# A change to a kernel

A Trainium2 kernel in raw Bass. Each change is traced through the code before it is run; then its result is given, and at the end why.

## The inputs

From the reference program:

~~~python
D_MODEL = 1024
BATCH = 1
SEQ = 1024
DEPTH = 2
N_HEADS_A = 8
HEAD_DIM_A = 64
ROT_DIM = HEAD_DIM_A // 4
ROPE_THETA = 500000.0
DILATED_BRANCHES = ((128, 1), (512, 4), (2048, 16))
N_HEADS_B = 4
DV_B = 128
DK_B = DV_B // 2
GATE_RANK = 16
GATE_TAU = 16.0
GLA_CHUNK = 64
D_SGU = D_MODEL
N_GROUPS_C = 8
GROUP_C = D_SGU // N_GROUPS_C
SGU_CHUNK = 128
D_FF = 2816
CONV_W = 3
A_WIDTH = N_HEADS_A * HEAD_DIM_A
B_QK = N_HEADS_B * DK_B
B_V = N_HEADS_B * DV_B
AB_SPLITS = (A_WIDTH, A_WIDTH, A_WIDTH, B_QK, B_QK, B_V, B_V, GATE_RANK)
W_IN_AB = 3 * A_WIDTH + 2 * B_QK + 2 * B_V + GATE_RANK
NEG = -1e30
EPS = 1e-6
kernel_name = 'hybrid_dilated_gla_sgu_convffn'
_drawn_inputs = setup_inputs
def setup_inputs(seed: int = 0) -> dict:
    key = jax.random.key(seed)
    ks = jax.random.split(key, 24)
    f32 = jnp.float32
    n_even = (DEPTH + 1) // 2
    n_odd = DEPTH // 2
    out_scale = (2 * DEPTH) ** -0.5
    def normal(k, shape, scale):
        return jax.random.normal(k, shape, f32) * scale
    def gain(k, shape):
        return 1.0 + 0.02 * jax.random.normal(k, shape, f32)
    x = normal(ks[0], (BATCH, SEQ, D_MODEL), 1.0)
    positions = (jnp.arange(SEQ, dtype=jnp.int32)[None, :]
                 + jax.random.randint(ks[1], (BATCH, 1), 0, 4096, dtype=jnp.int32))
    return {
        'x': x,
        'positions': positions,
        'norm_mix': gain(ks[2], (DEPTH, D_MODEL)),
        'norm_ffn': gain(ks[3], (DEPTH, D_MODEL)),
        'w_in_ab': normal(ks[4], (n_even, D_MODEL, W_IN_AB), D_MODEL ** -0.5),
        'w_gate_up': normal(ks[5], (n_even, GATE_RANK, B_QK), GATE_RANK ** -0.5),
        'b_gate_up': normal(ks[6], (n_even, B_QK), 0.1),
        'g_out_b': gain(ks[7], (n_even, DV_B)),
        'w_out_ab': normal(ks[8], (n_even, D_MODEL, D_MODEL), D_MODEL ** -0.5 * out_scale),
        'w_in_c': normal(ks[9], (n_odd, D_MODEL, 2 * D_SGU), D_MODEL ** -0.5),
        'g_sgu': gain(ks[10], (n_odd, D_SGU)),
        'w_spatial': normal(ks[11], (n_odd, N_GROUPS_C, SGU_CHUNK, SGU_CHUNK), SGU_CHUNK ** -0.5),
        'b_spatial': 1.0 + normal(ks[12], (n_odd, N_GROUPS_C, SGU_CHUNK), 0.05),
        'w_out_c': normal(ks[13], (n_odd, D_SGU, D_MODEL), D_SGU ** -0.5 * out_scale),
        'w_up': normal(ks[14], (DEPTH, D_MODEL, 2 * D_FF), D_MODEL ** -0.5),
        'conv_w': normal(ks[15], (DEPTH, CONV_W, 2 * D_FF), CONV_W ** -0.5),
        'conv_b': normal(ks[16], (DEPTH, 2 * D_FF), 0.01),
        'w_down': normal(ks[17], (DEPTH, D_FF, D_MODEL), D_FF ** -0.5 * out_scale),
        'norm_final': gain(ks[18], (D_MODEL,)),
    }
def setup_inputs(seed=0):
    import zlib
    import numpy as np
    out = dict(_drawn_inputs(seed))
    spreads = {}
    factors = {'norm_mix': 4.26,
     'norm_ffn': 5.096,
     'b_gate_up': 5.397,
     'g_out_b': 8.0,
     'g_sgu': 8.0,
     'b_spatial': 3.925,
     'conv_b': 8.0,
     'norm_final': 2.896}
    for name, (base, spread) in spreads.items():
        noise = np.random.default_rng([zlib.crc32(name.encode()), seed]).standard_normal(out[name].shape)
        drawn = base * np.exp(spread * noise) if base else spread * noise
        out[name] = jnp.asarray(drawn.astype(out[name].dtype))
    for name, factor in factors.items():
        out[name] = (out[name] * factor).astype(out[name].dtype)
    return out
~~~

## The kernel

This version passes the check below. Parts that the changes do not touch are left out, as marked.

~~~python
from contextlib import ExitStack
import numpy as np
import concourse.bass as bass
from concourse import mybir
F32 = mybir.dt.float32
F32R = mybir.dt.float32r
I32 = mybir.dt.int32
U32 = mybir.dt.uint32
ALU = mybir.AluOpType
ACT = mybir.ActivationFunctionType
P = 128
D = 1024
S = 1024
HALF = 512
KT = D // P
ST = S // P
NHP = 4
NBP = 2
CH = 64
NCH = S // CH
FT = 2816 // P
NBLK = FT // 2
ROT = 16
THETA = 500000.0
EPS = 1e-6
A_SCALE = 0.125
# ... lines 27 to 42 left out
def constant_arrays():
# ... lines 44 to 51 left out
    half = ROT // 2
# ... lines 53 to 62 left out
def build(nc, xT, pos, consts, logmul, gains, wgu, bgu, wgl, w_in, w_out, w_u, w_v, w_outc, wsT, bsp,
          w_up, w_dn, conv, outT):
    with ExitStack() as ctx:
        arena = -(-nc.sbuf_base // 64) * 64
        def sb(name, kb, shape, dt=F32):
            return nc.alloc_sbuf_tensor_at(name, shape, dt, offset=arena + int(kb * 1024))
        def sem(name):
            return ctx.enter_context(nc.semaphore(name))
        act_hi = sb("act_hi", 0, [P, KT, S], F32R)
        act_lo = sb("act_lo", 32, [P, KT, S], F32R)
        w_hi = sb("w_hi", 64, [P, 4, 1024], F32R)
        w_lo = sb("w_lo", 80, [P, 4, 1024], F32R)
        w_raw = sb("w_raw", 96, [P, 2, 1024])
        x = sb("x", 104, [P, KT, S])
        rstd = sb("rstd", 168, [P, S])
# ... lines 78 to 83 left out
        tiny = sb("tiny", 204.5, [P, 64])
# ... lines 85 to 89 left out
        oT = sb("oT", 136, [P, KT, S])
        vs = sb("vs", 136, [P, KT, ST, P])
# ... lines 92 to 94 left out
        ropeC = sb("ropeC", 184, [P, S])
        ropeS = sb("ropeS", 188, [P, S])
        lmul = sb("lmul", 192, [P, S])
        glT = sb("glT", 196, [P, S])
        scr = [104 + 4 * i for i in range(8)]
        b_k, b_q = sb("b_k", scr[0], [P, S]), sb("b_q", scr[1], [P, S])
        b_cum, b_e = sb("b_cum", scr[2], [P, S]), sb("b_e", scr[3], [P, S])
        b_kd, b_qe = sb("b_kd", scr[4], [P, S]), sb("b_qe", scr[5], [P, S])
        b_vn = sb("b_vn", scr[6], [P, ST, 2 * P])
        b_la = sb("b_la", 72, [P, ST, P])
        b_kdn = sb("b_kdn", 76, [P, ST, P])
# ... lines 106 to 109 left out
        b_v = sb("b_v", 180, [P, S])
        wgu_sb = sb("wgu_sb", 205, [P, 256])
        wgl_raw = sb("wgl_raw", 206, [P, KT * 16])
# ... lines 113 to 123 stand in the diff
        ps = ctx.enter_context(nc.psum_tensor("ps", [P, 8, HALF], F32))
        def slot2(r):
            b = 2 * (r % 4)
            return ps[:, b:b + 2, :].rearrange("p b n -> p (b n)")
# ... lines 128 to 131 left out
        s_x = [sem(f"x_loaded{k}") for k in range(KT)]
        s_wdma = [sem("w_loaded0"), sem("w_loaded1")]
        s_wsplit = sem("w_split")
        s_whi = sem("w_hi_done")
        s_proj = sem("projected")
        s_out = sem("out_stored")
        s_setup = sem("setup_done")
        class Norm:
            def __init__(self, name, col):
# ... lines 141 to 143 left out
                self.hi = sem(name + "_hi")
                self.lo = sem(name + "_lo")
                self.sum = sem(name + "_summed")
# ... lines 147 to 150 left out
        norms = [Norm("norm_a", G_MIX0), Norm("norm_f0", G_FFN0), Norm("norm_c", G_MIX1),
                 Norm("norm_f1", G_FFN1), Norm("norm_out", G_FIN)]
        N_B = 0
        N_A = N_B + 6 * NBP
        N_WO = N_A + 3 * NHP
# ... lines 156 to 158 left out
        N_CU = N_V + 8
        N_WOC = N_CU + KT
# ... lines 161 to 163 left out
        class Bsem:
            def __init__(self):
                self.ready = sem("b_result_ready")
# ... lines 167 to 173 left out
                self.state = sem("b_state")
                self.o = sem("b_out_steps")
                self.osq = sem("b_out_act")
# ... lines 177 to 183 stand in the diff
                self.k = sem("a_k_ready")
                self.q = sem("a_q_ready")
                self.s = sem("a_scores_ready")
# ... lines 187 to 196 stand in the diff
            def __init__(self, name):
                self.hi = sem(name + "_hi")
                self.lo = sem(name + "_lo")
                self.added = sem(name + "_added")
        WO, WOC = Osem("wo"), Osem("woc")
        class Fsem:
            def __init__(self, name):
# ... lines 204 to 207 left out
                self.gated = sem(name + "_gated")
# ... lines 209 to 211 left out
        class Csem:
            def __init__(self):
# ... lines 214 to 220 left out
                self.vn = sem("c_v_normed")
                self.ws = sem("c_spatial_masked")
                self.ready = sem("c_result_ready")
                self.free = sem("c_result_taken")
                self.u = sem("c_u_gelu")
                self.gated = sem("c_gated")
# ... lines 227 to 233 stand in the diff
        FFN_RESULTS = 4 * NBLK + KT * NBLK
        R_V = R_F0 + FFN_RESULTS
        R_CU = R_V + 2 * ST
        R_WOC = R_CU + KT
        R_F1 = R_WOC + KT
        block = ctx.enter_context(nc.Block())
        @block.sync
        def _(sp):
            def plain(n, src):
                if n >= 2:
                    sp.wait_ge(s_wsplit, n - 1)
                sp.dma_start(w_raw[:, n % 2, :], src).then_inc(s_wdma[n % 2], 16)
            def looped(base, per, i, t, src):
                sp.wait_ge(s_wsplit, i * per + (base + t - 1))
                sp.dma_start(w_raw[:, (base + t) % 2, :], src).then_inc(s_wdma[(base + t) % 2], 16)
# ... lines 249 to 251 left out
            for k in range(KT):
                sp.dma_start(x[:, k, :], xT[k]).then_inc(s_x[k], 16)
# ... lines 254 to 256 left out
            sp.dma_start(lmul[:], logmul).then_inc(s_tab, 16)
# ... lines 258 to 294 left out
        def _(pool):
# ... lines 296 to 328 left out
            for t in range(4):
                plain(N_V + t, t, (s_proj, R_V - KT if t < 2 else R_V))
            for t in range(4):
                plain(N_V + 4 + t, t, (C.slot, t + 1) if t < 3 else (s_proj, R_V + ST))
            for m in range(KT):
                plain(N_CU + m, m % 2, (C.slot, 4 + m) if m < 2 else (s_proj, R_CU + m - 1))
            plain(N_WOC, 0, (s_proj, R_WOC - 1))
            plain(N_WOC + 1, 1, (s_proj, R_WOC))
            with pool.Fori(0, (KT - 2) // 2) as i:
                for t in range(2):
                    looped(N_WOC + 2 + t, i, 2, t, (s_proj, i * 2 + (R_WOC + t + 1)))
# ... lines 340 to 347 stand in the diff
                out = out_of
                ins = None
                for h in range(2):
                    cols = slice(h * HALF, (h + 1) * HALF)
                    pe.matmul(out[:, cols], wh, act_hi_k[:, cols], start=first, stop=False)
                for h in range(2):
                    cols = slice(h * HALF, (h + 1) * HALF)
                    pe.matmul(out[:, cols], wh, act_lo_k[:, cols], start=False, stop=False)
                for h in range(2):
                    cols = slice(h * HALF, (h + 1) * HALF)
                    ins = pe.matmul(out[:, cols], wl, act_hi_k[:, cols], start=False, stop=last)
                return ins
            def project(out, slot, split_done, lo_sem=None):
                pe.wait_ge(s_wsplit, split_done)
                for k in range(KT):
                    if lo_sem is not None:
                        pe.wait_ge(lo_sem, k + 1)
                    ins = cross(out, act_hi[:, k, :], act_lo[:, k, :], w_hi[:, slot, k * P:(k + 1) * P],
                                w_lo[:, slot, k * P:(k + 1) * P], k, k == 0, k == KT - 1)
                ins.then_inc(s_proj, 1)
# ... lines 368 to 381 left out
            with pe.Fori(0, NBP) as i:
# ... lines 383 to 391 left out
                def proj(r, t):
                    need(r)
                    project(slot2(r), t % 2, i * 6 + (N_B + t + 1))
# ... lines 395 to 425 left out
                for g in range(4):
                    need(10 + g)
                    for c in range(4):
                        n = 4 * g + c
                        rows = slice(CH * (n % 2), CH * (n % 2) + CH)
# ... lines 431 to 436 left out
                for h in range(2):
                    need(15 + h)
                    rows = slice(64 * h, 64 * h + 64)
                    for st in range(ST):
                        cols = slice(st * P, (st + 1) * P)
                        ins = pe.matmul(slot2(15 + h)[:, cols], b_k[rows, cols], b_q[rows, cols], start=True, stop=True)
                    ins.then_inc(B.ready, 1)
                pe.wait_ge(B.state, i * 31 + 31)
                for h in range(2):
                    need(17 + h)
                    pe.wait_ge(B.free, i * 15 + (13 + h))
                    rows = slice(64 * h, 64 * h + 64)
                    out = slot2(17 + h)
                    att = b_att if h == 0 else b_cum
                    for st in range(ST):
                        pe.matmul(out[:, st * P:(st + 1) * P], b_vn[:, st, h * P:(h + 1) * P], att[:, st * P:(st + 1) * P],
                                  start=True, stop=True, skip_group_check=True)
                        for n in (2 * st, 2 * st + 1):
                            ins = pe.matmul(out[:, n * CH:(n + 1) * CH], b_st[rows, n, :], b_qe[rows, n * CH:(n + 1) * CH],
                                            start=False, stop=True, skip_group_check=True)
                    ins.then_inc(B.ready, 1)
                for h in range(2):
                    need(19 + h)
                    pe.wait_ge(B.osq, i * 6 + 3 * h + 1)
                    for c in range(2):
                        ins = pe.matmul(slot2(19 + h)[:, c * HALF:(c + 1) * HALF], ones[:], b_v[:, c * HALF:(c + 1) * HALF],
                                        start=True, stop=True)
# ... lines 464 to 535 stand in the diff
                    project(slot2(r), slot, split_done, lo_sem)
                def down(r0, par, ready_g, split_done, waits):
                    pe.wait_ge(F.glo, ready_g)
                    pe.wait_ge(s_wsplit, split_done)
                    for m in range(KT):
                        waits(r0 + m)
                        out = slot2(r0 + m)
                        for t in range(2):
                            ins = cross(out, g_hi[:, 2 * par + t, :], g_lo[:, 2 * par + t, :],
                                        w_hi[:, 2 + t, m * P:(m + 1) * P], w_lo[:, 2 + t, m * P:(m + 1) * P],
                                        m, t == 0, t == 1)
                        ins.then_inc(s_proj, 1)
# ... lines 548 to 562 left out
                last = 4 + 12 * (NBLK - 1)
# ... lines 564 to 567 left out
            def v_tile(half, st):
                n = 8 * half + st
                bank = n % 6
# ... lines 571 to 573 left out
                for k in range(KT):
                    slot, kk = k // 2, k % 2
# ... lines 576 to 579 left out
                    cols = slice(kk * HALF, (kk + 1) * HALF)
# ... lines 581 to 593 left out
            pe.wait_ge(norms[2].rstd, 1)
# ... lines 595 to 608 left out
            pe.wait_ge(C.vn, ST)
            for g in range(KT):
                r = 2 + g
                if r >= 4:
                    pe.wait_ge(C.free, r - 3)
                for n in range(ST):
                    ins = pe.matmul(slot2(r)[:, n * P:(n + 1) * P], vs[:, g, n, :], wst[:, g, :], start=True, stop=True)
# ... lines 616 to 622 stand in the diff
        @block.vector
        def _(dve):
            def carry_wait(j):
                dve.memset(carry[:, j:j + 1], 0.0)
            def norm_rstd(norm, psum):
                dve.wait_ge(norm.sum, 1)
                v, t = sq[:, 0, :], sq[:, 1, :]
                dve.tensor_scalar(v, psum, 1.0 / D, EPS, ALU.mult, ALU.add).then_inc(norm.var, 1)
                dve.wait_ge(norm.exp, 1)
                dve.scalar_tensor_tensor(t, v, -0.5, rstd[:], ALU.mult, ALU.mult).then_inc(norm.var, 1)
                dve.wait_ge(norm.var, 2)
                dve.tensor_tensor(v, t, rstd[:], ALU.mult).then_inc(norm.var, 1)
                dve.wait_ge(norm.var, 3)
                dve.scalar_tensor_tensor(rstd[:], v, 1.5, rstd[:], ALU.add, ALU.mult).then_inc(norm.rstd, 1)
            def accumulate(norm, k):
                dve.wait_ge(norm.sq, k + 1)
                if k:
                    dve.wait_ge(norm.acc, k)
                if k == 0:
                    dve.tensor_copy(acc[:], sq[:, 0, :]).then_inc(norm.acc, 1)
                else:
                    dve.tensor_tensor(acc[:], acc[:], sq[:, k % 2, :], ALU.add).then_inc(norm.acc, 1)
            def act_low(norm, k):
                dve.wait_ge(norm.hi, k + 1)
                dve.scalar_tensor_tensor(act_lo[:, k, :], x[:, k, :], gain[:, norm.col + k:norm.col + k + 1],
                                         act_hi[:, k, :].bitcast(F32), ALU.mult, ALU.subtract).then_inc(norm.lo, 1)
# ... lines 649 to 679 left out
            with dve.Fori(0, NBP) as i:
                weights = (0, 1, 3, 5, 9, 14)
                def ready(r):
# ... lines 683 to 688 left out
                def at(t, c):
                    return chunks(t)[:, :, c:c + 1].to_broadcast([P, NCH, CH])
# ... lines 691 to 727 left out
                for g in range(4):
                    ready(10 + g)
                    kv = slot2(10 + g)
                    for c in range(4):
# ... lines 732 to 735 left out
                        for h in range(2):
                            rows = slice(64 * h, 64 * h + 64)
# ... lines 738 to 757 left out
                for h in range(2):
# ... lines 759 to 762 left out
                    dve.tensor_scalar(v[:], slot2(19 + h), 1.0 / P, EPS, ALU.mult, ALU.add).then_inc(B.o, 1)
# ... lines 764 to 768 left out
                    dve.scalar_tensor_tensor(y[:], t[:], 1.5, y[:], ALU.add, ALU.mult).then_inc(B.o, 1)
                    dve.wait_ge(B.o, c0 + 4)
                    dve.scalar_tensor_tensor(t[:], o[:], gain[:, G_OUT:G_OUT + 1], y[:], ALU.mult, ALU.mult).then_inc(B.o, 1)
                    dve.wait_ge(B.o, c0 + 5)
                    dve.wait_ge(B.silu, i * 2 + (h + 1))
# ... lines 774 to 832 stand in the diff
                def up(n, r_slot, g):
                    dve.wait_ge(s_proj, n)
                    dve.tensor_tensor(fz[:, g, :], slot2(r_slot), rstd[:], ALU.mult).then_inc(F.free, 1)
                def taps(g, cid, tap0, tile):
                    dve.wait_ge(F.cid, cid)
                    c1 = cw[:, layer, bass.ds(tile, 1), 1:2].rearrange("p a b -> p (a b)")
                    c0 = cw[:, layer, bass.ds(tile, 1), 0:1].rearrange("p a b -> p (a b)")
                    dve.scalar_tensor_tensor(fc[:, g, 1:S], fz[:, g, 0:S - 1], c1, fc[:, g, 1:S],
                                             ALU.mult, ALU.add).then_inc(F.tap, 1)
                    dve.wait_ge(F.tap, tap0 + 1)
                    dve.scalar_tensor_tensor(fc[:, g, 2:S], fz[:, g, 0:S - 2], c0, fc[:, g, 2:S],
                                             ALU.mult, ALU.add).then_inc(F.tap, 1)
                def gate(tap, j, par, t):
                    dve.wait_ge(F.tap, tap)
                    dve.wait_ge(F.silu, j)
                    dve.tensor_tensor(fc[:, 1, :], fz[:, 0, :], fc[:, 1, :], ALU.mult).then_inc(F.gated, 1)
                    dve.wait_ge(F.ghi, j)
                    dve.tensor_tensor(g_lo[:, 2 * par + t, :], fc[:, 1, :], g_hi[:, 2 * par + t, :].bitcast(F32),
                                      ALU.subtract).then_inc(F.glo, 1)
                norm_rstd(norm, slot2(1))
                dve.wait_ge(norm.rstd, 1)
# ... lines 854 to 871 left out
                base = 4 + 12 * (NBLK - 1)
# ... lines 873 to 935 left out
        def _(act):
# ... lines 937 to 941 left out
            def high(norm, k):
                act.activation(act_hi[:, k, :], x[:, k, :], ACT.Copy, scale=gain[:, norm.col + k:norm.col + k + 1]
                               ).then_inc(norm.hi, 1)
            def square(norm, k):
                if k >= 2:
                    act.wait_ge(norm.acc, k - 1)
                act.activation(sq[:, k % 2, :], x[:, k, :], ACT.Square).then_inc(norm.sq, 1)
# ... lines 949 to 955 left out
            act.activation(ropeS[:], r_a[:], ACT.Sin).then_inc(s_rope_a, 1)
            act.activation(r_r[:], r_a[:], ACT.Sin, scale=0.5).then_inc(s_rope_a, 1)
            with act.Fori(0, NBP) as i:
                act.wait_ge(B.free, i * 15 + 4)
                act.activation(b_e[:], b_e[:], ACT.Exp).then_inc(B.e, 1)
                act.wait_ge(B.e, i * 6 + 1)
                act.activation(b_e[:], b_e[:], ACT.Ln, bias=1.0).then_inc(B.e, 1)
                act.wait_ge(B.dec, i * 6 + 1)
                act.activation(b_e[:], b_e[:], ACT.Exp).then_inc(B.e, 1)
                act.wait_ge(B.dec, i * 6 + 3)
                act.activation(b_v[:], b_e[:], ACT.Exp).then_inc(B.e, 1)
                act.wait_ge(B.e, i * 6 + 4)
                act.activation(b_e[:], b_e[:], ACT.Exp, scale=-1.0).then_inc(B.e, 1)
                act.activation(b_cum[:], b_cum[:], ACT.Exp).then_inc(B.e, 1)
# ... lines 970 to 972 left out
                for h in range(2):
                    act.wait_ge(B.free, i * 15 + (15 + h))
                    if h == 1:
                        act.wait_ge(B.ready, i * 15 + 14)
                    act.activation(b_v[:], (b_k if h == 0 else b_q)[:], ACT.Square).then_inc(B.osq, 1)
                    act.wait_ge(B.o, i * 14 + (2 + 6 * h + 1))
# ... lines 979 to 1038 stand in the diff
                    if cu_free is not None:
                        act.wait_ge(F.glo, cu_free)
                    act.activation(fc[:, g, :], fz[:, g, :], ACT.Identity, scale=tile_w, bias=tile_b).then_inc(F.cid, 1)
# ... lines 1042 to 1044 left out
                def g_high(j, par, t):
                    act.wait_ge(F.gated, j)
                    act.activation(g_hi[:, 2 * par + t, :], fc[:, 1, :], ACT.Copy).then_inc(F.ghi, 1)
# ... lines 1048 to 1068 left out
                base = 4 + 12 * (NBLK - 1)
                for m in range(KT):
                    act.wait_ge(F.free, base + m + 1)
# ... lines 1072 to 1077 left out
            for n in range(16):
                half, st = n // 8, n % 8
                act.wait_ge(s_proj, R_V + n + 1)
                vv = vs[:, 4 * half:4 * half + 4, st, :]
                act.activation(vv, ps[:, n % 6, :].rearrange("p (a b) -> p a b", b=P), ACT.Gelu_apprx_tanh,
                               scale=tiny[:, 20 + st:21 + st]).then_inc(C.vf, 1)
                act.wait_ge(C.vf, n + 1)
                act.activation(sq[:, 0, 0:HALF].rearrange("p (a b) -> p a b", b=P), vv, ACT.Square,
                               accum_out=tiny[:, 28 + n:29 + n]).then_inc(C.vsq, 1)
            act.wait_ge(C.t, 2)
            act.activation(tiny[:, 52:60], tiny[:, 44:52], ACT.Ln).then_inc(C.ta, 1)
            act.wait_ge(C.ta, 1)
            act.activation(tiny[:, 52:60], tiny[:, 52:60], ACT.Exp, scale=-0.5).then_inc(C.ta, 1)
# ... lines 1091 to 1097 stand in the diff
           w_spatial, b_spatial, w_out_c, w_up, conv_w, conv_b, w_down, norm_final):
    import concourse.bacc as bacc
    from concourse.bass_utils import run_bass_kernel_spmd
# ... lines 1101 to 1103 left out
    def cols(v):
# ... lines 1105 to 1143 left out
~~~

## The check

Each version is built for the chip and then run in the instruction-level simulator with its race detector on. The run must end, and the outputs must be finite and agree with the reference within bounds. A version can fail by a data race, a semaphore race, a deadlock, NaN or inf, wrong values, a read of memory that it has not written, or a refusal by the build. The simulator fills memory that was never written with NaN and refuses most reads of bytes that still belong to an earlier tile.

## Change 1, to the kernel above

~~~diff
--- before.py
+++ after.py
@@ -113,11 +113,13 @@
         wgl_hi = sb("wgl_hi", 206.5, [P, KT, 16], F32R)
         wgl_lo = sb("wgl_lo", 207, [P, KT, 16], F32R)
         a_vt = sb("a_vt", scr[0], [P, S])
-        a_vn = sb("a_vn", scr[1], [P, ST, P])
-        a_k, a_q = sb("a_k", scr[2], [P, S]), sb("a_q", scr[3], [P, S])
-        a_sh, a_t = sb("a_sh", scr[4], [P, S]), sb("a_t", scr[5], [P, S])
-        a_s = sb("a_s", scr[6], [P, 2, S])
+        a_vn = [sb("a_vn0", scr[1], [P, ST, P]), sb("a_vn1", 88, [P, ST, P])]
+        a_k = [sb("a_k0", scr[2], [P, S]), sb("a_k1", 72, [P, S])]
+        a_q = [sb("a_q0", scr[3], [P, S]), sb("a_q1", 76, [P, S])]
+        a_sh = sb("a_sh", scr[4], [P, S])
+        a_s = sb("a_s", scr[5], [P, 3, S])
         a_pt = sb("a_pt", 172, [P, 2, S])
+        a_o = sb("a_o", 180, [P, 2, P])
         pos_i = sb("pos_i", 152, [P, S], I32)
         r_a, r_n, r_r = sb("r_a", 176, [P, S]), sb("r_n", 136, [P, S]), sb("r_r", 140, [P, S])
         ident = cst[:, C_ID:C_ID + P]
@@ -177,7 +179,8 @@
         B = Bsem()
         class Asem:
             def __init__(self):
-                self.ready = sem("a_v_transposed")
+                self.half = sem("a_first_half_projected")
+                self.vt = sem("a_v_transposed")
                 self.free = sem("a_proj_taken")
                 self.vn = sem("a_v_by_position")
                 self.rope = sem("a_rope_steps")
@@ -187,10 +190,11 @@
                 self.max = sem("a_max_done")
                 self.e = sem("a_exp_done")
                 self.rl = sem("a_recip_done")
-                self.p = sem("a_probs_ready")
                 self.pt = sem("a_transposed")
                 self.ptf = sem("a_transposed_taken")
                 self.pv = sem("a_pv_done")
+                self.o = sem("a_out_scaled")
+                self.ot = sem("a_out_transposed")
                 self.of = sem("a_out_taken")
         A = Asem()
         class Osem:
@@ -227,7 +231,6 @@
         C = Csem()
         s_rope_v = sem("rope_vector_steps")
         s_rope_a = sem("rope_scalar_steps")
-        s_xr = sem("x_reloaded")
         R_A = 6 * NBP
         R_WO = R_A + 3 * NHP
         R_F0 = R_WO + KT
@@ -340,8 +343,23 @@
             ffn(N_F1, R_F1)
         def kv_col(c):
             return (c % 2) * HALF + (c // 2) * 256
-        def groups_before(u):
-            return sum(1 if v % 8 < 4 else 2 for v in range(u))
+        UNITS = 16 * NHP
+        V0, V1, T0, T1, K0, Q0, K1, Q1 = range(8)
+        def unit(U):
+            return U // 16, U % 16 // 2, U % 2
+        def groups(qt):
+            return range(0, qt + 1, 4)
+        def groups_before(U):
+            return sum(len(groups(unit(v)[1])) for v in range(U))
+        PIECES = (5, 4, 4, 3, 3, 2, 2, 2)
+        def part_step(part):
+            last = (7, 15, 16, 17, 25, 33, 41, 49)[part]
+            total = 0
+            for u in range(16):
+                total += PIECES[u // 2]
+                if last < total:
+                    return u
+        WO_ORDER = (4, 5, 6, 7, 0, 1, 2, 3)
         @block.tensor
         def _(pe):
             def cross(out_of, act_hi_k, act_lo_k, wh, wl, k, first, last):
@@ -464,72 +482,138 @@
                     ins.then_inc(B.ready, 1)
                 pe.wait_ge(B.o, i * 14 + 9)
             pe.wait_ge(B.free, 15 * NBP + 1)
-            with pe.Fori(0, NHP // 2) as i:
-                for e in range(2):
-                    def at(per, c):
-                        return i * (2 * per) + (per * e + c)
-                    def proj(t, bank):
-                        out = ps[:, bank:bank + 2, :].rearrange("p b n -> p (b n)")
-                        project(out, (N_A + 3 * e + t) % 2, i * 6 + (N_A + 3 * e + t + 1))
-                    proj(0, 0)
-                    proj(1, 2)
-                    pe.wait_ge(A.free, at(1, 1))
-                    for st in range(ST):
-                        ins = pe.transpose(slot2(2)[:, st * P:(st + 1) * P], a_vt[:, st * P:(st + 1) * P], ident)
-                    ins.then_inc(A.ready, 1)
-                    proj(2, 0)
-                    def scores(u):
-                        h, qt = u // 8, u % 8
-                        rows = slice(64 * h, 64 * h + 64)
-                        if u == 0:
-                            pe.wait_ge(A.k, at(1, 1))
-                            pe.wait_ge(A.q, at(1, 1))
-                        if u == 1:
-                            pe.wait_ge(A.vn, at(1, 1))
-                        if u >= 2:
-                            pe.wait_ge(A.max, at(16, u - 1))
-                        out = slot2(1 + u % 2)
-                        keys = (qt + 1) * P
-                        for c in range(0, keys, HALF):
-                            n = min(HALF, keys - c)
-                            ins = pe.matmul(out[:, c:c + n], a_q[rows, qt * P:(qt + 1) * P], a_k[rows, c:c + n],
-                                            start=True, stop=True)
-                        ins.then_inc(A.s, 1)
-                    scores(0)
-                    scores(1)
-                    for u in range(16):
-                        h, qt = u // 8, u % 8
-                        pe.wait_ge(A.p, at(16, u + 1))
-                        for gi, g0 in enumerate(range(0, qt + 1, 4)):
-                            g = groups_before(u) + gi
-                            if g >= 2:
-                                pe.wait_ge(A.ptf, at(24, g - 1))
-                            for kt in range(g0, min(g0 + 4, qt + 1)):
-                                ins = pe.transpose(ps[:, g % 2, (kt - g0) * P:(kt - g0 + 1) * P],
-                                                   a_s[:, u % 2, kt * P:(kt + 1) * P], ident)
-                            ins.then_inc(A.pt, 1)
-                        if u + 2 < 16:
-                            scores(u + 2)
-                        pe.wait_ge(A.ptf, at(24, groups_before(u + 1)))
-                        ob = u // 4
-                        if u % 4 == 0 and ob >= 2:
-                            pe.wait_ge(A.of, at(4, ob - 1))
-                        for kt in range(qt + 1):
-                            ins = pe.matmul(ps[64 * h:64 * h + 64, 6 + ob % 2, (qt % 4) * P:(qt % 4 + 1) * P],
-                                            a_vn[:, kt, 64 * h:64 * h + 64], a_pt[:, u % 2, kt * P:(kt + 1) * P],
-                                            start=(kt == 0), stop=(kt == qt))
-                        ins.then_inc(A.pv, 1)
-            def residual(O, base, before):
-                before()
-                for m in range(KT):
+            def half_tile(hp, t, h, bank, k):
+                n = N_A + 3 * hp + t
+                if k == 0:
+                    pe.wait_ge(s_wsplit, n + 1)
+                out, cols, wcols = ps[:, bank, :], slice(h * HALF, (h + 1) * HALF), slice(k * P, (k + 1) * P)
+                pe.matmul(out, w_hi[:, n % 2, wcols], act_hi[:, k, cols], start=(k == 0), stop=False)
+                pe.matmul(out, w_hi[:, n % 2, wcols], act_lo[:, k, cols], start=False, stop=False)
+                ins = pe.matmul(out, w_lo[:, n % 2, wcols], act_hi[:, k, cols], start=False, stop=(k == KT - 1))
+                if k == KT - 1:
+                    ins.then_inc(A.half if h == 0 else s_proj, 1)
+            def v_transposes(hp, h):
+                pe.wait_ge(A.free, 6 * hp + 1 + h)
+                for st in range(4 * h, 4 * h + 4):
+                    ins = pe.transpose(ps[:, h, (st % 4) * P:(st % 4 + 1) * P], a_vt[:, st * P:(st + 1) * P], ident)
+                ins.then_inc(A.vt, 1)
+            def piece(hp, j):
+                if j < 16:
+                    part, k = j // 8, j % 8
+                elif j < 18:
+                    part, k = T0 + j - 16, 0
+                else:
+                    part, k = K0 + (j - 18) // 8, (j - 18) % 8
+                if part == V0 or part == V1:
+                    if k == 0 and hp:
+                        pe.wait_ge(A.free, 6 * hp - 1 + part)
+                    half_tile(hp, 0, part, part, k)
+                elif part == T0 or part == T1:
+                    v_transposes(hp, part - T0)
+                elif part == K0 or part == Q0:
+                    if k == 0:
+                        pe.wait_ge(A.vn, 2 * hp + 1 + part - K0)
+                    half_tile(hp, 1 + part - K0, 0, part - K0, k)
+                else:
+                    if k == 0:
+                        pe.wait_ge(A.free, 6 * hp + 3 + part - K1)
+                    half_tile(hp, 1 + part - K1, 1, part - K1, k)
+            def wo_piece(m, j):
+                kk, h = j // 2, j % 2
+                k, n = WO_ORDER[kk], N_WO + m
+                if j == 0:
+                    pe.wait_ge(s_wsplit, n + 1)
+                pe.wait_ge(WO.lo, kk + 1)
+                out, cols, wcols = ps[:, 2 * m + h, :], slice(h * HALF, (h + 1) * HALF), slice(k * P, (k + 1) * P)
+                pe.matmul(out, w_hi[:, n % 2, wcols], act_hi[:, k, cols], start=(kk == 0), stop=False)
+                pe.matmul(out, w_hi[:, n % 2, wcols], act_lo[:, k, cols], start=False, stop=False)
+                ins = pe.matmul(out, w_lo[:, n % 2, wcols], act_hi[:, k, cols], start=False, stop=(kk == KT - 1))
+                if j == 2 * KT - 1:
+                    ins.then_inc(s_proj, 1)
+            def fill(U, part, parts):
+                hp, qt, h = unit(U)
+                if hp < NHP - 1:
+                    n = PIECES[qt]
+                    first = sum(PIECES[unit(v)[1]] for v in range(16 * hp, U))
+                    for j in range(n * part // parts, n * (part + 1) // parts):
+                        piece(hp + 1, first + j)
+                elif 4 <= U % 16 < 11:
+                    for j in range(2 * part // parts, 2 * (part + 1) // parts):
+                        wo_piece(0, 2 * (U % 16 - 4) + j)
+            def scores(U):
+                hp, qt, h = unit(U)
+                keys = (qt + 1) * P
+                pe.wait_ge(A.k, 2 * hp + (1 if qt < 4 else 2))
+                pe.wait_ge(A.q, 2 * hp + (1 if qt < 4 else 2))
+                if U >= 2:
+                    pe.wait_ge(A.max, U - 1)
+                rows, out = slice(64 * h, 64 * h + 64), slot2(1 + U % 2)
+                for c in range(0, keys, HALF):
+                    n = min(HALF, keys - c)
+                    ins = pe.matmul(out[:, c:c + n], a_q[hp % 2][rows, qt * P:(qt + 1) * P], a_k[hp % 2][rows, c:c + n],
+                                    start=True, stop=True)
+                ins.then_inc(A.s, 1)
+            def transposes(U, gi):
+                qt = unit(U)[1]
+                g = groups_before(U) + gi
+                pe.wait_ge(A.e, U + 1)
+                if g:
+                    pe.wait_ge(A.ptf, g)
+                for kt in range(4 * gi, min(4 * gi + 4, qt + 1)):
+                    ins = pe.transpose(ps[:, 6, (kt % 4) * P:(kt % 4 + 1) * P], a_s[:, U % 3, kt * P:(kt + 1) * P], ident)
+                ins.then_inc(A.pt, 1)
+            def values(U):
+                hp, qt, h = unit(U)
+                pe.wait_ge(A.ptf, groups_before(U + 1))
+                if U >= 4:
+                    pe.wait_ge(A.o, U - 3)
+                for kt in range(qt + 1):
+                    ins = pe.matmul(ps[:, 7, (U % 4) * 64:(U % 4 + 1) * 64], a_pt[:, U % 2, kt * P:(kt + 1) * P],
+                                    a_vn[hp % 2][:, kt, 64 * h:64 * h + 64], start=(kt == 0), stop=(kt == qt))
+                ins.then_inc(A.pv, 1)
+            def out_transpose(n):
+                pe.wait_ge(A.o, 2 * n + 2)
+                if n >= 2:
+                    pe.wait_ge(A.of, n - 1)
+                pe.transpose(ps[:, 7, 256 + (n % 2) * P:256 + (n % 2 + 1) * P], a_o[:, n % 2, :], ident).then_inc(A.ot, 1)
+            for j in range(42):
+                piece(0, j)
+            scores(0)
+            scores(1)
+            for j in range(42, 50):
+                piece(0, j)
+            for U in range(UNITS):
+                if U + 2 < UNITS:
+                    scores(U + 2)
+                fill(U, 0, 3)
+                transposes(U, 0)
+                fill(U, 1, 3)
+                if U:
+                    values(U - 1)
+                if len(groups(unit(U)[1])) == 2:
+                    transposes(U, 1)
+                fill(U, 2, 3)
+                if U % 2 and U >= 3:
+                    out_transpose((U - 3) // 2)
+            pe.wait_ge(A.max, UNITS)
+            for j in range(2):
+                wo_piece(1, j)
+            values(UNITS - 1)
+            for j in range(2, 4):
+                wo_piece(1, j)
+            out_transpose(UNITS // 2 - 1)
+            for j in range(4, 14):
+                wo_piece(1, j)
+            for m in range(2):
+                for j in range(14, 16):
+                    wo_piece(m, j)
+            def residual(O, base, first):
+                for m in range(first, KT):
                     if m >= 4:
                         pe.wait_ge(O.added, m - 3)
                     project(slot2(m), (base + m) % 2, base + m + 1, O.lo if m == 0 else None)
-            def before_wo():
-                pe.wait_ge(A.of, 4 * NHP)
-                pe.wait_ge(A.max, 16 * NHP)
-                pe.wait_ge(A.ptf, 24 * NHP)
-            residual(WO, N_WO, before_wo)
+            pe.wait_ge(A.of, UNITS // 2)
+            residual(WO, N_WO, 2)
             def ffn(F, base, norm, prev):
                 pe.wait_ge(prev.added, KT)
                 def up(r, t, slot, split_done, lo_sem=None):
@@ -616,7 +700,8 @@
                 ins.then_inc(C.ready, 1)
             for m in range(2, KT):
                 c_u(8 + m, m)
-            residual(WOC, N_WOC, lambda: pe.wait_ge(C.free, 16))
+            pe.wait_ge(C.free, 16)
+            residual(WOC, N_WOC, 0)
             ffn(f1, N_F1, norms[3], WOC)
             pe.wait_ge(f1.free, F_TOTAL)
             sum_squares(norms[4], slot2(0))
@@ -774,59 +859,103 @@
                     dve.tensor_tensor(oT[:, bass.ds(i * 2 + (4 + h), 1), :].rearrange("p a n -> p (a n)"), t[:],
                                       b_r[:, h, :], ALU.mult).then_inc(B.o, 1)
             dve.wait_ge(s_rope_v, rope_done)
-            with dve.Fori(0, NHP // 2) as i:
-                for e in range(2):
-                    def at(per, c):
-                        return i * (2 * per) + (per * e + c)
-                    dve.wait_ge(s_proj, i * 6 + (R_A + 3 * e + 1))
-                    dve.tensor_tensor(a_vt[:], slot2(0), rstd[:], ALU.mult).then_inc(A.free, 1)
-                    def rope(psum, out, sh, n0, done):
-                        carry_wait(0 if n0 == 0 else 1)
-                        dve.stream_shuffle(sh[:], psum, [(j + 8) % 16 if j < 16 else j for j in range(32)]
-                                           ).then_inc(A.rope, 1)
-                        dve.tensor_tensor(out[:], psum, ropeC[:], ALU.mult).then_inc(A.rope, 1)
-                        dve.wait_ge(A.rope, at(6, n0 + 1))
-                        dve.tensor_tensor(sh[:], sh[:], ropeS[:], ALU.mult).then_inc(A.rope, 1)
-                        dve.wait_ge(A.rope, at(6, n0 + 3))
-                        dve.tensor_tensor(out[:], out[:], sh[:], ALU.add).then_inc(done, 1)
-                    dve.wait_ge(s_proj, i * 6 + (R_A + 3 * e + 2))
-                    rope(slot2(1), a_k, a_sh, 0, A.k)
-                    dve.wait_ge(s_proj, i * 6 + (R_A + 3 * e + 3))
-                    rope(slot2(0), a_q, a_t, 3, A.q)
-                    def top(u):
-                        keys = (u % 8 + 1) * P
-                        dve.wait_ge(A.s, at(16, u + 1))
-                        carry_wait(2 + u % 2)
-                        dve.tensor_tensor_reduce(a_s[:, u % 2, 0:keys], slot2(1 + u % 2)[:, 0:keys],
-                                                 lmul[:, S - keys:S], -A_SCALE, 1e30, ALU.add, ALU.min,
-                                                 tiny[:, 8 + u % 2:9 + u % 2]).then_inc(A.max, 1)
-                    def scale(u):
-                        keys = (u % 8 + 1) * P
-                        dve.wait_ge(A.e, at(16, u + 1))
-                        dve.reciprocal(tiny[:, 16 + u % 2:17 + u % 2], tiny[:, 12 + u % 2:13 + u % 2]).then_inc(A.rl, 1)
-                        dve.wait_ge(A.rl, at(16, u + 1))
-                        dve.tensor_scalar(a_s[:, u % 2, 0:keys], a_s[:, u % 2, 0:keys],
-                                          tiny[:, 16 + u % 2:17 + u % 2], None, ALU.mult).then_inc(A.p, 1)
-                    top(0)
-                    for u in range(16):
-                        if u + 1 < 16:
-                            top(u + 1)
-                        scale(u)
+            def take_v(hp, h):
+                cols = slice(h * HALF, (h + 1) * HALF)
+                if h == 0:
+                    dve.wait_ge(A.half, 3 * hp + 1)
+                    if hp:
+                        dve.wait_ge(A.vn, 2 * hp)
+                else:
+                    dve.wait_ge(s_proj, R_A + 3 * hp + 1)
+                dve.tensor_tensor(a_vt[:, cols], ps[:, h, :], rstd[:, cols], ALU.mult).then_inc(A.free, 1)
+            def rope(hp, is_q, h):
+                cols, n = slice(h * HALF, (h + 1) * HALF), 4 * hp + 2 * h + is_q
+                psum, out, sh = ps[:, is_q, :], (a_q if is_q else a_k)[hp % 2][:, cols], a_sh[:, is_q * HALF:(is_q + 1) * HALF]
+                if h == 0:
+                    dve.wait_ge(A.half, 3 * hp + 2 + is_q)
+                else:
+                    dve.wait_ge(s_proj, R_A + 3 * hp + 2 + is_q)
+                dve.stream_shuffle(sh, psum, [(j + 8) % 16 if j < 16 else j for j in range(32)]).then_inc(A.rope, 1)
+                dve.tensor_tensor(out, psum, ropeC[:, cols], ALU.mult).then_inc(A.free, 1)
+                dve.wait_ge(A.rope, 2 * n + 1)
+                dve.tensor_tensor(sh, sh, ropeS[:, cols], ALU.mult).then_inc(A.rope, 1)
+                dve.wait_ge(A.free, 6 * hp + 3 + 2 * h + is_q)
+                dve.wait_ge(A.rope, 2 * n + 2)
+                dve.tensor_tensor(out, out, sh, ALU.add).then_inc(A.q if is_q else A.k, 1)
+            def top(U):
+                keys = (unit(U)[1] + 1) * P
+                dve.wait_ge(A.s, U + 1)
+                if U >= 3:
+                    dve.wait_ge(A.pt, groups_before(U - 2))
+                if U >= 4:
+                    dve.wait_ge(A.e, U - 3)
+                dve.tensor_tensor_reduce(a_s[:, U % 3, 0:keys], slot2(1 + U % 2)[:, 0:keys], lmul[:, S - keys:S],
+                                         -A_SCALE, 1e30, ALU.add, ALU.min, tiny[:, 8 + U % 4:9 + U % 4]).then_inc(A.max, 1)
+            def take_out(U):
+                n, h = U // 2, U % 2
+                dve.wait_ge(A.e, U + 1)
+                rl = tiny[:, 16 + U % 4:17 + U % 4]
+                dve.reciprocal(rl, tiny[:, 12 + U % 4:13 + U % 4]).then_inc(A.rl, 1)
+                dve.wait_ge(A.rl, U + 1)
+                dve.wait_ge(A.pv, U + 1)
+                if n >= 2:
+                    dve.wait_ge(A.ot, n - 1)
+                dve.tensor_scalar(a_o[:, n % 2, 64 * h:64 * h + 64], ps[:, 7, (U % 4) * 64:(U % 4 + 1) * 64], rl, None,
+                                  ALU.mult).then_inc(A.o, 1)
+            def take_transposed(n):
+                dve.wait_ge(A.ot, n + 1)
+                qt = n % ST
+                dve.tensor_copy(oT[:, n // ST, qt * P:(qt + 1) * P], ps[:, 7, 256 + (n % 2) * P:256 + (n % 2 + 1) * P]
+                                ).then_inc(A.of, 1)
+            def take_part(hp, part):
+                if part < 2:
+                    take_v(hp, part)
+                elif part >= K0:
+                    rope(hp, (part - K0) % 2, (part - K0) // 2)
+            def split_low(O, j, k):
+                dve.wait_ge(O.hi, j + 1)
+                t = oT[:, k, :] if O is WO else vs[:, k, :, :].rearrange("p a b -> p (a b)")
+                dve.tensor_tensor(act_lo[:, k, :], t, act_hi[:, k, :].bitcast(F32), ALU.subtract).then_inc(O.lo, 1)
+            for part in (V0, V1, K0, Q0):
+                take_part(0, part)
+            top(0)
+            take_part(0, K1)
+            top(1)
+            take_part(0, Q1)
+            for U in range(UNITS):
+                hp, u = U // 16, U % 16
+                if U + 2 < UNITS:
+                    top(U + 2)
+                if hp < NHP - 1:
+                    for part in range(8):
+                        if part_step(part) == u:
+                            take_part(hp + 1, part)
+                elif 2 <= u < 9:
+                    split_low(WO, u - 2, WO_ORDER[u - 2])
+                if U:
+                    take_out(U - 1)
+                if U % 2 and U >= 3:
+                    take_transposed((U - 3) // 2)
+            take_out(UNITS - 1)
+            take_transposed(UNITS // 2 - 1)
+            split_low(WO, KT - 1, NHP - 1)
             def residual(O, res, norm, reload):
-                for k in range(KT):
-                    dve.wait_ge(O.hi, k + 1)
-                    src = oT if O is WO else vs
-                    t = src[:, k, :] if O is WO else src[:, k, :, :].rearrange("p a b -> p (a b)")
-                    dve.tensor_tensor(act_lo[:, k, :], t, act_hi[:, k, :].bitcast(F32), ALU.subtract).then_inc(O.lo, 1)
-                if reload:
-                    dve.wait_ge(s_xr, 16 * KT)
+                if O is not WO:
+                    for k in range(KT):
+                        split_low(O, k, k)
                 for m in range(KT):
+                    if reload:
+                        dve.wait_ge(s_x[m], 32)
                     dve.wait_ge(s_proj, res + m + 1)
                     dve.tensor_tensor(x[:, m, :], x[:, m, :], slot2(m), ALU.add).then_inc(O.added, 1)
-                    if m:
+                    if 1 <= m < KT - 1:
                         accumulate(norm, m - 1)
+                act_low(norm, 0)
+                act_low(norm, 1)
+                accumulate(norm, KT - 2)
+                act_low(norm, 2)
                 accumulate(norm, KT - 1)
-                for k in range(KT):
+                for k in range(3, KT):
                     act_low(norm, k)
             residual(WO, R_WO, norms[1], True)
             def ffn(F, layer, res, norm, nxt, last):
@@ -979,60 +1108,73 @@
                     act.activation(b_kd[:], b_e[:], ACT.Ln).then_inc(B.osq, 1)
                     act.wait_ge(B.osq, i * 6 + (3 * h + 2))
                     act.activation(b_kd[:], b_kd[:], ACT.Exp, scale=-0.5).then_inc(B.osq, 1)
-            with act.Fori(0, NHP // 2) as i:
-                for e in range(2):
-                    def at(per, c):
-                        return i * (2 * per) + (per * e + c)
-                    act.wait_ge(A.ready, at(1, 1))
-                    act.activation(a_vn[:].rearrange("p a b -> p (a b)"), slot2(2), ACT.Copy).then_inc(A.vn, 1)
-                    def exp(u):
-                        keys = (u % 8 + 1) * P
-                        act.wait_ge(A.max, at(16, u + 1))
-                        act.activation(a_s[:, u % 2, 0:keys], a_s[:, u % 2, 0:keys], ACT.Exp, scale=-1.0,
-                                       bias=tiny[:, 8 + u % 2:9 + u % 2], accum_out=tiny[:, 12 + u % 2:13 + u % 2]
-                                       ).then_inc(A.e, 1)
-                    def take(u):
-                        qt = u % 8
-                        for gi, g0 in enumerate(range(0, qt + 1, 4)):
-                            g = groups_before(u) + gi
-                            n = min(g0 + 4, qt + 1) - g0
-                            act.wait_ge(A.pt, at(24, g + 1))
-                            if u >= 2:
-                                act.wait_ge(A.pv, at(16, u - 1))
-                            act.activation(a_pt[:, u % 2, g0 * P:(g0 + n) * P], ps[:, g % 2, 0:n * P], ACT.Copy
-                                           ).then_inc(A.ptf, 1)
-                    def out(u):
-                        h, ob = u // 8, u // 4
-                        act.wait_ge(A.pv, at(16, u + 1))
-                        rows = slice(64 * h, 64 * h + 64)
-                        act.activation(oT[rows, bass.ds(i * 2 + e, 1), (ob % 2) * HALF:(ob % 2 + 1) * HALF
-                                          ].rearrange("p a n -> p (a n)"), ps[rows, 6 + ob % 2, :], ACT.Copy
-                                       ).then_inc(A.of, 1)
-                    exp(0)
-                    for u in range(16):
-                        if u + 1 < 16:
-                            exp(u + 1)
-                        take(u)
-                        if u % 4 == 0 and u:
-                            out(u - 1)
-                    out(15)
-            act.wait_ge(A.of, 4 * NHP)
-            for k in range(KT):
-                act.dma_start(x[:, k, :], xT[k]).then_inc(s_xr, 16)
-            def residual(O, norm, src):
-                for k in range(KT):
-                    if O is WOC:
-                        act.wait_ge(C.gated, k + 1)
-                        if k == 0:
-                            act.wait_ge(s_proj, R_WOC)
-                    act.activation(act_hi[:, k, :], src(k), ACT.Copy).then_inc(O.hi, 1)
-                for m in range(KT):
+            def take_vn(hp, h):
+                act.wait_ge(A.vt, 2 * hp + h + 1)
+                if hp >= 2:
+                    act.wait_ge(A.pv, 16 * (hp - 1))
+                act.activation(a_vn[hp % 2][:, 4 * h:4 * h + 4, :].rearrange("p a b -> p (a b)"), ps[:, h, :], ACT.Copy
+                               ).then_inc(A.vn, 1)
+            def exp(U):
+                keys = (unit(U)[1] + 1) * P
+                act.wait_ge(A.max, U + 1)
+                if U >= 4:
+                    act.wait_ge(A.rl, U - 3)
+                act.activation(a_s[:, U % 3, 0:keys], a_s[:, U % 3, 0:keys], ACT.Exp, scale=-1.0,
+                               bias=tiny[:, 8 + U % 4:9 + U % 4], accum_out=tiny[:, 12 + U % 4:13 + U % 4]
+                               ).then_inc(A.e, 1)
+            def take(U, gi):
+                n = min(4, unit(U)[1] + 1 - 4 * gi)
+                act.wait_ge(A.pt, groups_before(U) + gi + 1)
+                if U >= 2:
+                    act.wait_ge(A.pv, U - 1)
+                act.activation(a_pt[:, U % 2, 4 * gi * P:(4 * gi + n) * P], ps[:, 6, 0:n * P], ACT.Copy).then_inc(A.ptf, 1)
+            def split_high(O, k):
+                src = oT[:, k, :] if O is WO else vs[:, k, :, :].rearrange("p a b -> p (a b)")
+                act.activation(act_hi[:, k, :], src, ACT.Copy).then_inc(O.hi, 1)
+            take_vn(0, 0)
+            take_vn(0, 1)
+            exp(0)
+            exp(1)
+            for U in range(UNITS):
+                hp, u = U // 16, U % 16
+                take(U, 0)
+                if U + 2 < UNITS:
+                    exp(U + 2)
+                if len(groups(unit(U)[1])) == 2:
+                    take(U, 1)
+                if hp < NHP - 1:
+                    for h in range(2):
+                        if part_step(T0 + h) == u:
+                            take_vn(hp + 1, h)
+                elif 1 <= u < 8:
+                    if u == 1:
+                        act.wait_ge(s_proj, R_WO)
+                        act.wait_ge(B.o, 14 * NBP)
+                    if u == 7:
+                        act.wait_ge(A.of, 24)
+                    split_high(WO, WO_ORDER[u - 1])
+                if U == UNITS - 8:
+                    act.wait_ge(A.pv, 16 * (NHP - 1))
+                    act.wait_ge(A.q, 2 * NHP)
+                    for k in range(5):
+                        act.dma_start(x[:, k, :], xT[k]).then_inc(s_x[k], 16)
+            act.wait_ge(A.pt, 24 * NHP)
+            for k in range(5, KT):
+                act.dma_start(x[:, k, :], xT[k]).then_inc(s_x[k], 16)
+            act.wait_ge(A.of, UNITS // 2)
+            split_high(WO, NHP - 1)
+            def residual(O, res, norm):
+                for m in range(KT - 1):
                     act.wait_ge(O.added, m + 1)
                     square(norm, m)
-                for k in range(KT):
+                act.wait_ge(s_proj, res + KT)
+                high(norm, 0)
+                high(norm, 1)
+                act.wait_ge(O.added, KT)
+                square(norm, KT - 1)
+                for k in range(2, KT):
                     high(norm, k)
-            act.wait_ge(B.o, 14 * NBP)
-            residual(WO, norms[1], lambda k: oT[:, k, :])
+            residual(WO, R_WO, norms[1])
             def ffn(F, layer, norm, nxt, last):
                 def start(g, n, tile_w, tile_b, cu_free):
                     act.wait_ge(F.free, n)
@@ -1091,7 +1233,12 @@
             for m in range(KT):
                 act.wait_ge(C.free, m + 1 if m < 2 else 8 + m + 1)
                 act.activation(cz[:, m % 2, :], cz[:, m % 2, :], ACT.Gelu_apprx_tanh).then_inc(C.u, 1)
-            residual(WOC, norms[3], lambda k: vs[:, k, :, :].rearrange("p a b -> p (a b)"))
+            for k in range(KT):
+                act.wait_ge(C.gated, k + 1)
+                if k == 0:
+                    act.wait_ge(s_proj, R_WOC)
+                split_high(WOC, k)
+            residual(WOC, R_WOC, norms[3])
             ffn(f1, 1, norms[3], norms[4], True)
             guess(norms[4])
 def kernel(x, positions, norm_mix, norm_ffn, w_in_ab, w_gate_up, b_gate_up, g_out_b, w_out_ab, w_in_c, g_sgu,
~~~

### Trace

1. The hunks, in order.
   - Buffers: `a_vn`, `a_k` and `a_q` are doubled, with new homes at 88, 72 and 76 KiB. `a_s` becomes three slots at 124, and `a_o` is new at 180.
   - Semaphores: `A.half`, `A.vt`, `A.o` and `A.ot` are added. `A.ready`, `A.p` and `s_xr` go.
   - Helpers: `unit`, `groups`, `PIECES`, `part_step` and `WO_ORDER` are added.
   - PE: attention becomes 64 straight-line units. Projection pieces use banks 0/1, scores 2-5, probability transposes 6, and values plus output transposes 7. WO tiles 0 and 1 are interleaved.
   - DVE: new `take_v`, `rope`, `top`, `take_out`, `take_transposed` and `split_low`. `carry_wait` goes from these places.
   - ACT: new `take_vn`, `exp`, `take`, `split_high`, the x reload on `s_x`, and a reordered residual.

2. SBUF homes. `w_hi` slots 2,3 are bytes 72-80 KiB and `w_lo` slot 2 begins at 88. Attention and WO weights use slots `n % 2`, so `a_k1`, `a_q1` and `a_vn1` are clear of them. `a_s` is 12 KiB, 124-136, ending where `oT` begins. `a_o` takes 1 KiB at 180, under `b_v`, whose B readers precede attention. The pool lines guarding FFN slots 2,3 are left out, so no fault is claimed there.

3. Do pieces and consumers agree? `PIECES` per unit accumulate to 5, 10, 14, 18, 22, 26, 29, 32, 35, 38, 40, 42, 44, 46, 48, 50. `part_step` gives V0 at u=1, V1, T0 and T1 at 3, K0 at 5, Q0 at 8, K1 at 11, Q1 at 15. At u=3 PE reaches T1, which waits for V1 taken. DVE takes V1 in the same trip after `top(U+2)`, whose scores were issued first. No cycle arises. K0 at u=4 waits `A.vn` 2hp+1, supplied by ACT at u=3.

4. Projection banks. `A.free` reaches 6hp+1..6hp+6 in the order V0, V1, K0, Q0, K1, Q1. V0 of the next pair waits 6hp-1, which is K1 taken from bank 0. V1 waits 6hp, which is Q1 taken from bank 1. K1 and Q1 wait 6hp+3 and 6hp+4. Each reuse is covered. `s_proj` rises only on second halves, three per pair, so `R_WO` = `R_A` + 12 still holds for weight slots.

5. Prologue. Pieces 0-41 produce V, T, K0, Q0 and K1. DVE takes V0, V1, K0 and Q0, then `top(0)` needs `scores(0)`, issued after piece 41. K1 only needs free=3. Pieces 42-49 need free=4, already given. This runs.

6. Slots of three and four. `top(U)` writes `a_s[U % 3]` after `A.pt >= groups_before(U - 2)`, so units up to U-3 are transposed. U=3 waits 3 groups, which are units 0 to 2. `tiny` columns 8-11 and 12-15, modulo 4, are covered by `A.e >= U-3` and `A.rl >= U-3`. `a_pt[U % 2]` is covered by `A.pv >= U-1`. Groups total 24 per pair, 96 in all.

7. Values. `a_pt` as stationary gives queries on partitions and 64 columns, and `rl` is per query. The transpose of `a_o` gives the two heads stacked, stored at `oT[:, n // ST]`. The layout is right.

8. x reload. At U=56 ACT has `A.pv >= 48` and `A.q >= 8`, which retire `a_vt`, `a_vn0`, `a_k0`, `a_q0` and `a_sh`. x[5..7] overlays `a_s` and waits for `A.pt` = 96. DVE waits `s_x[m] >= 32`, two loads of 16. Closed.

9. WO interleave. `wo_piece(0,0)` at U=52 writes bank 0. `scores(54)` before it waited `A.max >= 53`, and DVE issued `top(52)` after Q1 of pair 3 at U=47. ACT overwrites `act_hi` only after `s_proj >= R_WO`. Its reads of `oT[0]` and `oT[1]` follow `A.max` values that DVE raises after storing them, and `A.of >= 24` guards `oT[2]`. Tile 1 goes to banks 2,3 after `A.max` = 64.

10. Residual tail. `square(7)` needs acc 6, given at m=6 by `accumulate(5)`. `act_low(2)` needs `high(2)`, after that square. No deadlock.

11. Removed `carry_wait`. The waits themselves remain before the shuffle and the reduce. Whether those instructions need a carrier is not shown.

12. Bank 7. It holds values in columns 0-255 and output transposes in 256-511. Are PE writes kept apart from DVE reads? At U=3, PE runs `values(2)`, raising `A.pv` to 3. Then `out_transpose(0)` waits only `A.o >= 2` and writes `ps[:, 7, 256:384]`. DVE `take_out(2)` waits `A.pv >= 3` and reads `ps[:, 7, 128:192]`. `A.o >= 2` names `take_out(1)`, not `take_out(2)`. No wait orders the pair, and both span all partitions.

13. It repeats. `values(3)` at U=4 waits `A.ptf` and has no `A.o` wait for U<4, so nothing makes it wait for `take_out(2)` or `take_transposed(0)`, both reads of bank 7. In a middle trip, `values(20)` waits `A.o >= 17`, leaving `take_out(19)` free to read during it. Columns are disjoint, so byte for byte no data is overwritten. The Trainium skill's PSUM page says two engines on one bank and quadrant collide even at disjoint columns, and that guarding must be by bank and quadrant, not by address. Banks 0-6 are each handed over whole, bank 7 is not.

14. Weighing. Buffers, counts, liveness and arithmetic close. The standing fault is the unordered PE write and DVE read in bank 7, first at U=3. If only overlapping bytes were compared, the column waits would carry the kernel through, which is the main doubt. The forecast is a bank conflict reported as a race.

Verdict before the run: it fails with a data race (chance of passing: 42 in 100).

### Result

The version failed with a data race.

~~~text
PsumBankConflict: PSUM bank conflict (core 0): DVE READ(ps) and the earlier PE WRITE(ps) both use PSUM bank 7, partitions 0-31, and nothing orders them: the earlier instruction is PE instruction #1073 and engine DVE is only synchronized with PE instructions through #1057.
Prior Instruction I-1675 :  PE Matmult wait:S[a_transposed_taken]>=2 out=[dt.float32@ps_set+3648:[[4096, 128], [1, 64]]] in=[dt.float32@a_vn0_96_set+64:[[1024, 128], [1, 64]], dt.float32@a_pt_104_set+1024:[[2048, 128], [1, 128]]] start_tensor_calc=True stop_tensor_calc=True tile_size=(128, 128) tile_position=(0, 0)  update:S[a_pv_done]++1
Current Instruction I-7546 : DVE TensorScalarPtr wait:S[a_pv_done]>=1 out=[dt.float32@a_o_105_set:[[256, 128], [1, 64]]] in=[dt.float32@ps_set+3584:[[4096, 128], [1, 64]], dt.float32@tiny_62_set+16:[[64, 128], [1, 1]]] op0=AluOpType.mult reverse0=False op1=AluOpType.bypass reverse1=False apply_transpose=False is_tensor_scalar_addr=False is_scalar_tensor_tensor=False is_tensor_tensor_scan=False negate_second_output=False  update:S[a_out_scaled]++1
~~~

## Trying a fix

Steps 12 and 13 found it. The message shows the startup case: PE #1073 is `values(1)` at bank 7 column 64, while `take_out(0)` reads column 0 after `a_pv_done`>=1. Each bank-7 writer must wait for the preceding DVE read, in `values` and `out_transpose` alike.

~~~diff
--- before.py
+++ after.py
@@ -566,6 +566,8 @@
                 hp, qt, h = unit(U)
                 pe.wait_ge(A.ptf, groups_before(U + 1))
-                if U >= 4:
-                    pe.wait_ge(A.o, U - 3)
+                if U:
+                    pe.wait_ge(A.o, U)
+                if U >= 3:
+                    pe.wait_ge(A.of, (U - 1) // 2)
                 for kt in range(qt + 1):
                     ins = pe.matmul(ps[:, 7, (U % 4) * 64:(U % 4 + 1) * 64], a_pt[:, U % 2, kt * P:(kt + 1) * P],
@@ -573,7 +575,5 @@
                 ins.then_inc(A.pv, 1)
             def out_transpose(n):
-                pe.wait_ge(A.o, 2 * n + 2)
-                if n >= 2:
-                    pe.wait_ge(A.of, n - 1)
+                pe.wait_ge(A.o, min(2 * n + 3, UNITS))
                 pe.transpose(ps[:, 7, 256 + (n % 2) * P:256 + (n % 2 + 1) * P], a_o[:, n % 2, :], ident).then_inc(A.ot, 1)
             for j in range(42):
~~~

Bank 7 now alternates: a PE write, its DVE read, then the next PE write. Before `values(U)`, exactly `(U - 1) // 2` output transposes have been issued; the last `out_transpose` needs 64, hence `min`. The new waits name work whose inputs PE has already issued, so no cycle appears. The remaining risk is a later fault in the WO overlap, the x reload or left-out lines, because the first run stopped early in attention. Chance of passing: 77 in 100.

The patched version passed the check.

The pass confirms that the new waits close the bank 7 conflict and that they form no cycle; the patched version was not run on a chip. The patch cures the fault. `values(U)` can no longer overlap `take_out(U - 1)`, nor `out_transpose(n)` overlap `take_out(2 * n + 2)`. Both changed places were tested together, so neither is proven alone. The remaining risk that the forecast named, a later fault, did not show in the check.

## Why change 1 failed

The rule that decides the case, backed by the Trainium skill's PSUM page, is that two engines on one bank and quadrant need an order even at disjoint columns. Before the change, `A.ptf` and `A.of` guarded PE's reuse of whole banks 0/1 and 6/7.

A chip is at risk too: the PSUM page measured PE-write with VectorE-read overlaps raising `PSUM_COLLISION`, with wrong reads. Whether these two overlap in time on a chip was not run.

The trace in hindsight. The verdict before the run was right. Steps 12 and 13 decided it: bank 7 shared by PE and DVE with column-only guards.

Step 14's "first at U=3" is false: the conflict already exists in trip U=2, before any output transpose.

Step 6's "U=3 waits 3 groups, which are units 0 to 2" is false. `groups_before(1)` is 1, unit 0 only, which is still enough for slot `U % 3`.

The result settles step 14's doubt: disjoint columns do not excuse the pair. Step 2's pool lines are left out. Step 11 left the `carry_wait` question open; the patched version also lacks it in attention, so the check does not object there.

To carry over. When a change packs several small results into one PSUM bank, list every engine's reads and writes of that bank and order each pair from two different engines that meet in one 32-partition quadrant, whatever their columns, starting with the first units where reuse guards such as `U >= 4` are inactive.
